# A change to a kernel

A Trainium2 kernel in raw Bass. Each change is traced through the code before it is run; then its result is given, and at the end why.

## The inputs

From the reference program:

~~~python
D_MODEL = 1024
BATCH = 1
SEQ = 1024
DEPTH = 2
CHUNK = 64
HEAD_DIM = 64
A_HEADS = 8
A_KV_HEADS = 2
A_GROUP = A_HEADS // A_KV_HEADS
A_WINDOW = 128
A_LEFT_CHUNKS = A_WINDOW // CHUNK - 1
ROPE_THETA = 500000.0
ROT_DIM = HEAD_DIM // 4
B_HEADS = 8
B_LEFT_CHUNKS = 8
MAX_REL = 128
N_REL = 2 * MAX_REL + 1
A_Q = A_HEADS * HEAD_DIM
A_KV = A_KV_HEADS * HEAD_DIM
B_W = B_HEADS * HEAD_DIM
QKV_WIDTH = A_Q + 2 * A_KV + 3 * B_W
MIX_WIDTH = A_Q + B_W
QKV_SPLITS = (A_Q, A_Q + A_KV, A_Q + 2 * A_KV, A_Q + 2 * A_KV + B_W, A_Q + 2 * A_KV + 2 * B_W)
D_FF = 2816
CONV_W = 3
PLE_DIM = 256
EPS = 1e-6
NEG_INF = -1e30
kernel_name = "hybrid_swa_sink_chunk_relpos_convffn_ple"
_drawn_inputs = setup_inputs
def setup_inputs(seed: int = 0) -> dict:
    key = jax.random.key(seed)
    ks = jax.random.split(key, 20)
    f32 = jnp.float32
    nrm = lambda k, shape, scale: jax.random.normal(k, shape, f32) * scale
    gain = lambda k, shape: 1.0 + 0.02 * jax.random.normal(k, shape, f32)
    return {
        "x": nrm(ks[0], (BATCH, SEQ, D_MODEL), 1.0),
        "p": nrm(ks[1], (DEPTH, BATCH, SEQ, PLE_DIM), 1.0),
        "attn_norm": gain(ks[2], (DEPTH, D_MODEL)),
        "w_qkv": nrm(ks[3], (DEPTH, D_MODEL, QKV_WIDTH), D_MODEL ** -0.5),
        "a_q_norm": gain(ks[4], (DEPTH, HEAD_DIM)),
        "a_k_norm": gain(ks[5], (DEPTH, HEAD_DIM)),
        "a_sinks": nrm(ks[6], (DEPTH, A_HEADS), 0.5),
        "b_q_norm": gain(ks[7], (DEPTH, HEAD_DIM)),
        "b_k_norm": gain(ks[8], (DEPTH, HEAD_DIM)),
        "b_rel_bias": nrm(ks[9], (DEPTH, N_REL, B_HEADS), 0.5),
        "w_o": nrm(ks[10], (DEPTH, MIX_WIDTH, D_MODEL), MIX_WIDTH ** -0.5),
        "ffn_norm": gain(ks[11], (DEPTH, D_MODEL)),
        "w_up": nrm(ks[12], (DEPTH, D_MODEL, 2 * D_FF), D_MODEL ** -0.5),
        "conv_w": nrm(ks[13], (DEPTH, CONV_W, 2 * D_FF), CONV_W ** -0.5),
        "conv_b": nrm(ks[14], (DEPTH, 2 * D_FF), 0.02),
        "w_down": nrm(ks[15], (DEPTH, D_FF, D_MODEL), D_FF ** -0.5),
        "ple_norm": gain(ks[16], (DEPTH, D_MODEL)),
        "w_ple_gate": nrm(ks[17], (DEPTH, D_MODEL, D_MODEL), D_MODEL ** -0.5),
        "w_ple_proj": nrm(ks[18], (DEPTH, PLE_DIM, D_MODEL), PLE_DIM ** -0.5),
    }
def setup_inputs(seed=0):
    import zlib
    import numpy as np
    out = dict(_drawn_inputs(seed))
    spreads = {}
    factors = {'attn_norm': 8.0,
     'a_q_norm': 8.0,
     'a_k_norm': 8.0,
     'a_sinks': 8.0,
     'b_q_norm': 8.0,
     'b_k_norm': 8.0,
     'ffn_norm': 3.129,
     'conv_b': 3.12,
     'ple_norm': 47.288}
    for name, (base, spread) in spreads.items():
        noise = np.random.default_rng([zlib.crc32(name.encode()), seed]).standard_normal(out[name].shape)
        drawn = base * np.exp(spread * noise) if base else spread * noise
        out[name] = __import__('jax').numpy.asarray(drawn.astype(out[name].dtype))
    for name, factor in factors.items():
        out[name] = (out[name] * factor).astype(out[name].dtype)
    return out
~~~

## The kernel

This version passes the check below. Parts that the changes do not touch are left out, as marked.

~~~python
import concourse.bass as bass
from concourse import mybir
from contextlib import ExitStack
DEPTH, SEQ, D_MODEL = 2, 1024, 1024
P = 128
TT = SEQ // P
KT = D_MODEL // P
HD = 64
A_HEADS, A_KV, B_HEADS = 8, 2, 8
A_GROUP = A_HEADS // A_KV
A_Q, A_K, A_V = 0, 512, 640
B_Q, B_K, B_V = 768, 1280, 1792
# ... lines 13 to 25 left out
UNITS = 2 * FFN_GROUPS
# ... lines 27 to 42 left out
D_TARGETS = {2: (("C21", 1), ("C22", -1)), 5: (("C11", -1), ("C12", 1)), 3: (("C12", 1), ("C22", 1)),
             4: (("C11", 1), ("C21", 1)), 7: (("C11", 1),), 1: (("C11", 1), ("C22", 1)), 6: (("C22", 1),)}
D_BANKS = ((0, 1, 2, 6), (3, 4, 5, 7))
STEPS_OF = (LEFT + 1) // 2
BATCHES, ADDS = 7 * STEPS_OF, 48
VROWS = {5: 0, 2: 1, 1: 2, 6: 3, 7: 4, 4: 5, 3: 6}
TAIL = STEPS_OF - 1
PRODUCTS, COPIES, COMBINED, SUMS = 7 * UNITS - 3, 4 * UNITS - 3, 3 * UNITS, 4 * (UNITS - 1)
MADE = ("S3", "S1", "S2", "S4")
SUM_ORDER = (("S3", 0), ("S1", 0), ("S3", 1), ("S2", 0), ("S1", 1), ("S2", 1), ("S4", 0), ("S4", 1))
HIGH_ORDER = (("S3", 0), ("S1", 0), ("S3", 1), ("S1", 1), ("S2", 0), ("S2", 1), ("S4", 0), ("S4", 1))
LOW_ORDER = (("S1", 0), ("S1", 1), ("S2", 0), ("S2", 1), ("S3", 0), ("S3", 1), ("S4", 0), ("S4", 1))
RING_AT = {2: 0, 3: 1, 7: 2, 4: 3, 1: 4, 5: 5, 6: 6}
BLOCKS, BLOCK_RING = ("B11", "B12", "B21", "B22"), (6, 3, 7, 4)
FIRST, MIDDLE, LAST = (1, 2, 5, 6, 7, 3), (1, 2, 5, -4, 6, 3, 7), (5, 2, -4, 1, 3, 6, 7, 4)
HALF_ONE_DONE, ROWS_ONE_DONE, BLOCKS_DONE = 1, 2, 4
HS_VECTOR, HS_SCALAR = (0, 2, 4, 5, 6, 7), (1, 3)
XSTEPS = 2 * KT
SECOND_ORDER = (0, 1, 4, 5, 2, 3, 6, 7)
CONSTS = 16 * 6
FILLS = B_FILLS + A_FILLS
XFILLS = 5 * KT
NORMS, STEPS = 4, 5
def products_of(u):
    return BLOCKS if u == 0 else FIRST if u == 1 else LAST if u == UNITS - 1 else MIDDLE
def step_k(n):
    return n if n < KT else SECOND_ORDER[n - KT]
def products_before(u):
    return 7 * u - 4 if u >= 2 else 4 * u
def product_number(u, p):
    if p == 4 and u == 0:
        return products_before(2) - 3
    if p == 4 and u < UNITS - 1:
        u, p = u + 1, -4
    return products_before(u) + products_of(u).index(p) + 1
def copy_number(u, what):
    if u == 1 and what == "before":
        return 3
    order = {BLOCKS: ("own",), FIRST: ("s1", "s5", "s2"), MIDDLE: ("s1", "s5", "before", "s2"),
             LAST: ("s5", "before", "s1", "s2", "own")}[products_of(u)]
    return (4 * (u - 1) if u >= 2 else u) + order.index(what) + 1
def combined_number(u, what):
    return 3 * u + ("C11", "C12", "C22").index(what) + 1
def tap_number(u, j):
    return 2 * u + (1 if j else 2)
def batch_product(b):
    return D_ORDER[b // STEPS_OF]
def batch_tiles(b):
    first = b % STEPS_OF * 2
    return first, min(2, LEFT - first)
def loads_of(b):
    return sum(x % 4 == b % 4 and x != TAIL for x in range(b + 1))
def loads_in_layer(b):
    return sum(x % 4 == b % 4 and x != TAIL for x in range(BATCHES))
def adds_through(n):
    return 4 * sum(len(D_TARGETS[p]) for p in D_ORDER[:n])
def gate_number(u, j):
    return u // 2 * 2 + (1 if j else 2)
def window(kind, t):
    if kind == "B":
        return P * min(5, t + 1), 0
    return (WIN_A, HD) if t else (P, P)
def key_tiles(kind, t):
    if kind == "B":
        return [(j, max(0, t - 4) + j) for j in range(min(5, t + 1))]
    return [(0, t - 1), (1, t)] if t else [(1, 0)]
def fills(kind, head):
    q, k = ([(x, half, b) for half in range(2)] for x, b in (("q", head % 2), ("k", kv(kind, head + (kind == "A")))))
    if kind == "B" and head == 0:
        return [(x, half, 0) for half in range(2) for x in ("k", "q")]
    if kind == "B" or head == 0:
        return [("k", half, kv(kind, head)) for half in range(2)] + q
    return q + k if (head + 1) % A_GROUP == 0 and head + 1 < A_HEADS else q
def fill_number(kind, head):
    return sum(len(fills(kind, x)) for x in range(head))
def fills_behind(kind, heads, n):
    t = n % TT
    if kind == "B":
        return [(n // TT + 1, f) for f in {0: (0, 1), 1: (2,), 2: (3,)}.get(t, ())]
    head = n // TT + 2
    return [(head, f) for f in {2: (0,), 4: (1,), 6: (2, 3)}.get(t, ()) if head < heads and f < len(fills(kind, head))]
# ... lines 124 to 127 left out
def trunk(nc, x, p_cols, w_qkv, w_o, w_up, w_down, w_gate, w_proj, norm_cols, conv_cols,
          a_gains, a_sinks, b_cols, bias_rows, ident_in, cos_in, sin_in, out):
    F, R = mybir.dt.float32, mybir.dt.float32r
# ... lines 131 to 133 left out
    with ctx:
# ... lines 135 to 230 left out
        kept = sb("kept", [P, 3, HALF], F, r1)
# ... lines 232 to 266 left out
        ps = ctx.enter_context(nc.psum_tensor("ps", [P, 8, HALF], F))
# ... lines 268 to 274 left out
        def variant(name, sums=False):
            if name in ("A12", "S4"):
                return (sum_two if sums else x_two)[:, ("A12", "S4").index(name)]
            if name in ("S2", "A21"):
                return (sum_one if sums else x_one)[:, 0]
            return (sum_four if sums else x_four)[:, ("A11", "S1", "S3", "A22").index(name)]
# ... lines 281 to 367 left out
        s_hs_ready = sem("hs_ready")
# ... lines 369 to 413 left out
        s_kept = sem("kept")
        s_combined = sem("combined")
        s_tap = sem("tap")
# ... lines 417 to 424 left out
        s_ad_low = sem("ad_low")
        s_bd_sum = sem("bd_sum")
        s_bd_high = sem("bd_high")
        s_bd_low = sem("bd_low")
# ... lines 429 to 455 left out
        def _(sp):
# ... lines 457 to 466 left out
            with sp.Fori(0, DEPTH) as L:
# ... lines 468 to 524 left out
                    next_unit(i, 2, 3)
                def load_variant(b):
                    first, n = batch_tiles(b)
                    sp.dma_start(ad_part(b, 1, True),
                                 v_rows[first:first + n, VROWS[batch_product(b)]].rearrange("g p n -> p g n")) \
                        .then_inc(ad_loaded[b % 4], 16)
                def batch_done(b):
                    sp.wait_ge(s_d_used, L * 7 * STEPS_OF + (b + 1))
                    settled(sp)
                def load_down(name, k):
                    n, cols = min(2, LEFT - 2 * k), int(name[2]) - 1
                    first = ((int(name[1]) - 1) * LEFT + 2 * k) * P
                    sp.dma_start(wd(name, k), tiled(w_down[ds(L, 1), first:first + n * P, cols * HALF:(cols + 1) * HALF])) \
                        .then_inc(wd_loaded[name][k], 16)
                def last_unit(p):
                    sp.wait_ge(s_u_done, L * PRODUCTS + product_number(UNITS - 1, p))
                    settled(sp)
                sp.wait_ge(s_u_low, L * PRODUCTS + product_number(UNITS - 2, 3))
                settled(sp)
                store_variants(0, 0, FFN_GROUPS - 2)
                load_variant(0)
                last_unit(5)
                for k in range(4):
                    load_down("B11", k)
                last_unit(1)
                load_variant(1)
                for k in (4, 5):
                    load_down("B11", k)
                last_unit(6)
                load_variant(2)
                load_variant(3)
                for b in range(4, BATCHES):
                    batch_done(b - 4)
                    if b != TAIL:
                        load_variant(b)
# ... lines 560 to 567 stand in the diff
                        load_down("B22", 2 * b - 7)
                    if b == 7:
                        store_variants(0, 0, FFN_GROUPS - 1)
                    if b == 8:
                        sp.wait_ge(s_v_stored, L * (48 * FFN_GROUPS) + 48 * FFN_GROUPS)
                        settled(sp)
                    if 8 <= b < 8 + STEPS_OF:
                        load_down("B12", b - 8)
                    if 14 <= b < 14 + STEPS_OF:
                        load_down("B21", b - 14)
                    if b == 28:
                        sp.dma_start(pT_raw[:, :, :], tiled(p_cols[ds(L, 1)])).then_inc(s_p_loaded, 16)
                for n in range(2):
                    cols = slice(n * HALF, (n + 1) * HALF)
                    load(P0 + 5 * n, 0, 0, rows2(P0 + 5 * n, HALF), tiled(w_proj[ds(L, 1), :, cols]))
                    for j in range(4):
                        load(P0 + 5 * n + 1 + j, 0, 0, rows2(P0 + 5 * n + 1 + j, HALF),
                             tiled(w_gate[ds(L, 1), 256 * j:256 * j + 256, cols]))
            out_rows = out.rearrange("b (t p) d -> p (b t) d", p=P)
            for t in range(TT):
                sp.wait_ge(s_gate_added, (DEPTH - 1) * 2 * TT + TT + t + 1 + C_GATE)
                sp.dma_start(out_rows[:, t, :], h[:, t, :]).then_inc(s_stored, 16)
            sp.wait_ge(s_stored, 16 * TT)
        @block.gpsimd
        def _(pool):
            passed[pool] = sem("pool_passed")
            nc.gpsimd.sem_inc(s_rope_step, C_ROPE)
            nc.gpsimd.memset(warm_in[:, :], 1.0).then_inc(s_warm_set, 1)
            nc.gpsimd.memset(w_raw[:, :, :], 0.0).then_inc(s_w_low_ready, C_LOW)
            nc.gpsimd.memset(qk_cols[:, DEPTH * 2:DEPTH * 2 + 1], -(HD ** -0.5))
            nc.gpsimd.memset(qk_cols[:, DEPTH * 2 + 1:DEPTH * 2 + 2], 1.0)
            pool.dma_start(ext_in[:, :], bias_rows).then_inc(s_ext_loaded, 16)
            pool.wait_ge(s_ext_loaded, 16)
            nc.gpsimd.tensor_scalar(ext_in[:, :], ext_in[:, :], -1.0, None, ALU.mult).then_inc(s_ext_negated, 1)
            pool.wait_ge(s_ext_negated, 1)
# ... lines 603 to 608 left out
            with pool.Fori(0, DEPTH) as L:
# ... lines 610 to 660 left out
                            .then_inc(s_kn_ready, 1)
                        if not first or b:
                            norm_copy(q_nat[:, b], i * 128 + (B_Q + b * HD), i * 2 + (B_Q // HD + b)) \
                                .then_inc(s_qn_ready, 1)
                        if first and b == 0:
                            pool.wait_ge(s_w_used, L * SLOTS + O0 + C_USED)
                        pool.wait_ge(s_head_done, L * 16 + i * 2 + (b + 1))
                        settled(pool)
                        nc.gpsimd.tensor_copy(v_nat[:, b], qkv[:, :, ds(i * 128 + (B_V + b * HD), HD)]) \
                            .then_inc(s_vn_ready, 1)
                copies(0, True)
                with pool.Fori(1, B_HEADS // 2) as i:
                    copies(i, False)
                for hd in range(A_HEADS):
                    before = B_FILLS + fill_number("A", hd - 1) if hd else B_FILLS - 4
                    pool.wait_ge(s_fill_ready, L * FILLS + (before + C_FILL))
                    for x, half, b in fills("A", hd):
                        if half == 0 and x == "k":
                            norm_copy(k_nat[:, b], A_K + b * HD, A_K // HD + b).then_inc(s_kn_ready, 1)
                        elif half == 0:
                            norm_copy(q_nat[:, b], hd * HD, hd).then_inc(s_qn_ready, 1)
                for j in range(7):
                    low(O0 + j + 1)
                def unit(i, c, u, sums_at):
                    order = products_of(u)
                    number = L * SUMS + i * (4 * c) + 4 * (u - 1)
                    done = L * PRODUCTS + i * (7 * c) + products_before(u)
                    b11, b12, b21, b22 = (weights(u, x) for x in ("B11", "B12", "B21", "B22"))
                    def t2():
                        pool.wait_ge(s_u_sum, number + 2)
                        nc.gpsimd.tensor_tensor(weight_of(u, 6), b22, weight_of(u, 5), ALU.subtract).then_inc(s_u_sum, 1)
                    def t4():
                        pool.wait_ge(s_u_sum, number + 3)
                        if u > 1:
                            pool.wait_ge(s_u_low, L * PRODUCTS + i * (7 * c) + product_number(u - 1, 4))
# ... lines 696 to 701 stand in the diff
                    for n, p in enumerate(order):
                        if n == sums_at[0]:
                            t2()
                        if n == sums_at[1]:
                            t4()
                        at = ring(abs(p))
                        pool.wait_ge(s_u_high, done + (n + 1))
                        nc.gpsimd.tensor_tensor(at[:, 1, :].rearrange("p (k n) -> p k n", k=4),
                                                weight_of(u - 1 if p < 0 else u, abs(p)),
                                                at[:, 0, :].bitcast(F).rearrange("p (k n) -> p k n", k=4),
                                                ALU.subtract).then_inc(s_u_low, 1)
                for n in range(2):
                    pool.wait_ge(s_u_high, L * PRODUCTS + n + 1)
                    nc.gpsimd.tensor_tensor(block_split(n, 1), weights(0, BLOCKS[n]), block_split(n, 0).bitcast(F),
                                            ALU.subtract).then_inc(s_u_low, 1)
                unit(0, 0, 1, (2, 4))
                with pool.Fori(0, U_LOOP) as i:
                    for u in (2, 3):
                        unit(i, 2, u, (2, 4))
                unit(0, 0, UNITS - 2, (2, 4))
                unit(0, 0, UNITS - 1, (0, 3))
                for slot in range(P0, SLOTS):
                    low(slot)
        @block.scalar
        def _(act):
            passed[act] = sem("act_passed")
            act.wait_ge(s_warm_set, 1)
            nc.scalar.sem_inc(s_qkv_copied, C_COPIED)
            def table(function):
                nc.scalar.activation(warm_out[:, :], warm_in[:, :], function)
            act.wait_ge(s_first_loaded, 32)
            with act.Fori(0, DEPTH) as L:
                def high(slot, c=0, i=0):
                    act.wait_ge(raw_loaded[slot % 2], L * RAW_DMAS + i * (8 * c) + 16 * (slot // 2 + 1))
                    act.wait_ge(s_w_used, L * SLOTS + i * c + (slot + 1))
# ... lines 737 to 927 left out
                for t in range(TT // 2, TT):
                    square(t)
                norm_root(2, slice(TT // 2, TT))
                step_high(4)
                step_copy(4)
                block_high(2)
                block_high(3)
                def variant_high(name, half):
                    act.wait_ge(s_variant_sum, L * 8 + SUM_ORDER.index((name, half)) + 1)
                    if name == "S1":
                        act.wait_ge(s_xfill, L * XFILLS + 4 * KT)
                    if name == "S4":
                        act.wait_ge(s_variant_low, L * 8 + LOW_ORDER.index(("S1", 1)) + 1)
                    if name == "S2":
                        act.wait_ge(s_u_done, L * PRODUCTS + ROWS_ONE_DONE)
                    k = slice(2 * half, 2 * half + 2)
                    nc.scalar.activation(variant(name)[:, 0, k], sum_of(name)[:, k], ACT.Copy) \
                        .then_inc(s_variant_high, 1)
                def keep(i, c, u, what, p, follows, free):
                    act.wait_ge(s_u_done, L * PRODUCTS + i * (7 * c) + product_number(u, p))
                    if u > 1:
                        act.wait_ge(s_combined, L * COMBINED + i * (3 * c) + combined_number(u - 1, free))
                    nc.scalar.activation(kept[:, ("s1", "s2", "s5").index(what), :], bank_of(u, p), ACT.Copy) \
                        .then_inc(s_kept, 1)
                def keep_s1(i, c, u):
                    keep(i, c, u, "s1", 1, 6, "C11")
                def keep_s2(i, c, u):
                    keep(i, c, u, "s2", 6, 7, "C12")
                def keep_s5(i, c, u):
                    keep(i, c, u, "s5", 5, 3, "C22")
                def copy_c21(i, c, u):
                    act.wait_ge(s_u_done, L * PRODUCTS + i * (7 * c) + product_number(u, 4))
                    if u >= 2:
                        act.wait_ge(s_conv_done, L * (2 * UNITS) + i * (2 * c) + tap_number(u - 2, 0))
                    nc.scalar.activation(c_up[u % 2][:, 0, HALF:], bank_of(u, 4), ACT.Copy).then_inc(s_kept, 1)
                def tap(i, c, u, j):
                    m = i * (c // 2) + (u // 2 + j * LEFT + u % 2 * FT)
                    if j:
                        act.wait_ge(s_combined, L * COMBINED + i * (3 * c) + combined_number(u, "C22"))
                    else:
                        act.wait_ge(s_combined, L * COMBINED + i * (3 * c) + combined_number(u, "C11"))
                        what = (u, "own") if u in (0, UNITS - 1) else (u + 1, "before")
                        act.wait_ge(s_kept, L * COPIES + i * (4 * c) + copy_number(*what))
                    if u == UNITS - 1:
                        if j:
                            act.wait_ge(s_v_stored, L * (48 * FFN_GROUPS) + 48 * (u // 2))
                    elif u and (u % 2 == 0) == bool(j):
                        prior = (u, 1) if u % 2 else (u - 1, 0)
                        act.wait_ge(s_silu_done, L * PAIRS + i * c + gate_number(*prior))
                    elif u or not j:
                        prior = (u - 1, 0) if u % 2 else (u, 1)
                        act.wait_ge(s_conv_done, L * (2 * UNITS) + i * (2 * c) + tap_number(*prior))
                    settled(act)
                    nc.scalar.activation(conv_at(u, j), c_up[u % 2][:, j, :], ACT.Identity,
                                         bias=ccols[:, ds(L * (8 * FT) + m + 3 * 2 * FT, 1)],
                                         scale=ccols[:, ds(L * (8 * FT) + m + 2 * 2 * FT, 1)]).then_inc(s_tap, 1)
                def silu(i, c, u, j):
                    if u % 2:
                        act.wait_ge(s_conv_done, L * (2 * UNITS) + i * (2 * c) + tap_number(u, j))
                        if 1 < u < UNITS - 1 and j:
                            act.wait_ge(s_v_stored, L * (48 * FFN_GROUPS) + i * (24 * c) + 48 * (u // 2))
                        nc.scalar.activation(hc_g[:, j, :], conv_at(u, j), ACT.Silu).then_inc(s_silu_done, 1)
                def unit(i, c, u):
                    unit_high(i, c, u, 3)
                    tap(i, c, u - 1, 1)
                    keep_s1(i, c, u)
                    unit_high(i, c, u, 4)
                    unit_high(i, c, u, 5)
                    silu(i, c, u - 1, 1)
                    keep_s5(i, c, u)
                    unit_high(i, c, u, 6)
                    copy_c21(i, c, u - 1)
                    tap(i, c, u - 1, 0)
                    unit_high(i, c, u + 1, 0)
                    keep_s2(i, c, u)
                    unit_high(i, c, u + 1, 1)
                    silu(i, c, u - 1, 0)
                    unit_high(i, c, u + 1, 2)
# ... lines 1006 to 1011 left out
                def bd_high(b):
                    p, k = batch_product(b), b % STEPS_OF
                    if len(D_WEIGHTS[p]) == 1:
                        act.wait_ge(wd_loaded[D_WEIGHTS[p][0]][k], L * 16 + 16)
                        if b >= 3:
                            act.wait_ge(s_d_used, L * 7 * STEPS_OF + (b - 3 + 1))
                        else:
                            act.wait_ge(s_u_done, L * PRODUCTS + product_number(UNITS - 1, (3, 6, 4)[b]))
                    else:
                        act.wait_ge(s_bd_sum, L * (BATCHES - 2 * STEPS_OF) + (b - 2 * STEPS_OF + 1))
                    nc.scalar.activation(bd_part(b, 0), weight_source(b), ACT.Copy).then_inc(s_bd_high, 1)
                for n in range(5, XSTEPS):
                    step_high(n)
                    step_copy(n)
                    if n in (6, 8, 10):
                        unit_high(0, 0, 1, (6, 8, 10).index(n))
                    if n == XSTEPS - 2:
                        variant_high("S3", 0)
                variant_high("S1", 0)
                variant_high("S3", 1)
                act.wait_ge(s_u_done, L * PRODUCTS + HALF_ONE_DONE)
                act.wait_ge(s_variant_sum, L * 8 + SUM_ORDER.index(("S2", 0)) + 1)
                for j in range(2):
                    nc.scalar.activation(c_up[0][:, j, 0:HALF], ps[:, 4 + j, :], ACT.Copy).then_inc(s_combined, 1)
                variant_high("S1", 1)
                variant_high("S2", 0)
                variant_high("S2", 1)
                unit_high(0, 0, 1, 3)
                act.wait_ge(s_u_done, L * PRODUCTS + BLOCKS_DONE)
                nc.scalar.activation(c_up[0][:, 0, HALF:], ps[:, 6, :], ACT.Copy).then_inc(s_kept, 1)
                nc.scalar.activation(c_up[0][:, 1, HALF:], ps[:, 7, :], ACT.Copy).then_inc(s_combined, 1)
                keep_s1(0, 0, 1)
                unit_high(0, 0, 1, 4)
                variant_high("S4", 0)
                unit_high(0, 0, 1, 5)
# ... lines 1047 to 1057 stand in the diff
                unit(0, 0, UNITS - 2)
                last = UNITS - 1
                unit_high(0, 0, last, 3)
                tap(0, 0, last - 1, 1)
                keep_s5(0, 0, last)
                unit_high(0, 0, last, 4)
                unit_high(0, 0, last, 5)
                copy_c21(0, 0, last - 1)
                tap(0, 0, last - 1, 0)
                unit_high(0, 0, last, 6)
                keep_s1(0, 0, last)
                unit_high(0, 0, last, 7)
                keep_s2(0, 0, last)
                for b in range(2):
                    ad_high(b)
                    bd_high(b)
                tap(0, 0, last, 1)
                copy_c21(0, 0, last)
                tap(0, 0, last, 0)
                for b in range(2, BATCHES):
                    ad_high(b)
                    bd_high(b)
                    if b in (2, 3):
                        silu(0, 0, last, 3 - b)
                    if b == 34:
                        act.wait_ge(s_p_loaded, L * 16 + 16)
                        for k in range(2):
                            nc.scalar.activation(pT[:, k, 0, :], pT_raw[:, k, :], ACT.Copy).then_inc(s_p_high, 1)
                act.wait_ge(s_d_used, L * 7 * STEPS_OF + (BATCHES - 2))
                high(P0)
                act.wait_ge(s_d_used, L * 7 * STEPS_OF + BATCHES)
                high(P0 + 1)
                for n in range(2):
                    for t in range(TT):
                        if t < ROW:
# ... lines 1093 to 1119 left out
        def _(dve):
# ... lines 1121 to 1131 left out
            with dve.Fori(0, DEPTH) as L:
# ... lines 1133 to 1328 left out
                def scale_tiles(tiles):
                    for t in tiles:
                        nc.vector.tensor_scalar(scaled_tile(t), h[:, t, :], h_rstd[:, t:t + 1], None, ALU.mult) \
                            .then_inc(s_hs_ready, 1)
# ... lines 1333 to 1336 left out
                def variant_sum(name, half):
# ... lines 1338 to 1345 left out
                    elif name == "S2":
                        dve.wait_ge(s_variant_sum, L * 8 + SUM_ORDER.index(("S1", half)) + 1)
                        dve.wait_ge(s_u_done, L * PRODUCTS + ROWS_ONE_DONE)
                        one, other, op = sum_of("S1")[:, k], quarter("A11", 2 * half), ALU.subtract
                    else:
                        dve.wait_ge(s_variant_sum, L * 8 + SUM_ORDER.index(("S2", half)) + 1)
                        one, other, op = quarter("A12", 2 * half), sum_of("S2")[:, k], ALU.subtract
                    nc.vector.tensor_tensor(sum_of(name)[:, k], one, other, op).then_inc(s_variant_sum, 1)
                def variant_low(name, half):
                    dve.wait_ge(s_variant_high, L * 8 + HIGH_ORDER.index((name, half)) + 1)
# ... lines 1356 to 1365 left out
                scale_tiles(HS_VECTOR[:2])
# ... lines 1367 to 1377 left out
                scale_tiles(HS_VECTOR[2:4])
# ... lines 1379 to 1385 left out
                scale_tiles(HS_VECTOR[4:])
# ... lines 1387 to 1408 left out
                def combine(i, c, u, what, p, part, into):
                    dve.wait_ge(s_u_done, L * PRODUCTS + i * (7 * c) + product_number(u, p))
                    dve.wait_ge(s_kept, L * COPIES + i * (4 * c) + copy_number(u, part))
                    nc.vector.tensor_tensor(into, bank_of(u, p), kept[:, ("s1", "s2", "s5").index(part), :],
                                            ALU.add).then_inc(s_combined, 1)
                def c11(i, c, u):
                    if u % 2 and u > 1:
                        dve.wait_ge(s_v_stored, L * (48 * FFN_GROUPS) + i * (24 * c) + 48 * (u // 2))
                    combine(i, c, u, "C11", 2, "s1", c_up[u % 2][:, 0, 0:HALF])
                def c12(i, c, u):
                    combine(i, c, u, "C12", 3, "s2", c_up[u % 2][:, 1, 0:HALF])
                def c22(i, c, u):
                    combine(i, c, u, "C22", 7, "s5", c_up[u % 2][:, 1, HALF:])
                def conv(i, c, u, j):
                    m = i * (c // 2) + (u // 2 + j * LEFT + u % 2 * FT)
                    src, at = c_up[u % 2][:, j, :], conv_at(u, j)
                    dst = at if u % 2 else hc_a[:, j, :]
                    number = L * (2 * UNITS) + i * (2 * c) + tap_number(u, j)
                    dve.wait_ge(s_tap, number)
                    nc.vector.scalar_tensor_tensor(
                        out=at[:, 1:], in0=src[:, :SEQ - 1], scalar=ccols[:, ds(L * (8 * FT) + m + 2 * FT, 1)],
                        in1=at[:, 1:], op0=ALU.mult, op1=ALU.add).then_inc(s_conv_mid, 1)
                    if u >= 2 and u % 2 == 0:
                        dve.wait_ge(s_gated, L * PAIRS + i * c + gate_number(u - 2, j))
                    dve.wait_ge(s_conv_mid, number)
                    if u % 2 == 0:
                        nc.vector.tensor_copy(dst[:, 0:2], at[:, 0:2])
                    nc.vector.scalar_tensor_tensor(
                        out=dst[:, 2:], in0=src[:, :SEQ - 2], scalar=ccols[:, ds(L * (8 * FT) + m, 1)],
                        in1=at[:, 2:], op0=ALU.mult, op1=ALU.add).then_inc(s_conv_done, 1)
# ... lines 1439 to 1456 left out
                def unit(i, c, u):
                    conv(i, c, u - 1, 1)
                    c11(i, c, u)
                    gate(i, c, u - 1, 1)
                    conv(i, c, u - 1, 0)
                    c12(i, c, u)
                    gate(i, c, u - 1, 0)
                    c22(i, c, u)
                    act_sums(i, c, u - 1)
                def bd_sum(b):
                    p, k = batch_product(b), b % STEPS_OF
                    if len(D_WEIGHTS[p]) == 2:
                        one, other = D_WEIGHTS[p]
                        dve.wait_ge(wd_loaded[one][k], L * 16 + 16)
                        dve.wait_ge(wd_loaded[other][k], L * 16 + 16)
                        dve.wait_ge(s_d_used, L * 7 * STEPS_OF + (b - 3 + 1))
                        nc.vector.tensor_tensor(bd_part(b, 1, True), wd(one, k), wd(other, k),
                                                ALU.subtract if p in D_MINUS else ALU.add).then_inc(s_bd_sum, 1)
                def ad_low(b):
                    dve.wait_ge(s_ad_high, L * 7 * STEPS_OF + (b + 1))
                    nc.vector.tensor_tensor(ad_part(b, 1), ad_part(b, 1, True), ad_part(b, 0).bitcast(F),
                                            ALU.subtract).then_inc(s_ad_low, 1)
                def bd_low(b):
                    dve.wait_ge(s_bd_high, L * 7 * STEPS_OF + (b + 1))
                    nc.vector.tensor_tensor(bd_part(b, 1), weight_source(b), bd_part(b, 0).bitcast(F),
                                            ALU.subtract).then_inc(s_bd_low, 1)
                def add_product(n, t):
                    p = D_ORDER[n]
                    if t < 3:
                        dve.wait_ge(s_d_full, L * 21 + (3 * n + t + 1))
                    else:
                        dve.wait_ge(s_d_used, L * 7 * STEPS_OF + STEPS_OF * (n + 1))
                    for name, sign in D_TARGETS[p]:
                        half, cols = int(name[1]) - 1, int(name[2]) - 1
                        tile = 4 * half + t
                        if n < 2 and tile % 2 == 0:
                            dve.wait_ge(h_loaded[tile // 2], L * 32 + 32)
                        hc = h[:, tile, cols * HALF:(cols + 1) * HALF]
                        if n:
# ... lines 1496 to 1502 stand in the diff
                unit(0, 0, UNITS - 2)
                last = UNITS - 1
                conv(0, 0, last - 1, 1)
                conv(0, 0, last - 1, 0)
                c11(0, 0, last)
                c12(0, 0, last)
# ... lines 1509 to 1518 stand in the diff
                        gate(0, 0, last, 1)
                        conv(0, 0, last, 0)
                    if b == 3:
                        gate(0, 0, last, 0)
                        dve.wait_ge(s_gated, L * PAIRS + PAIRS)
                        dve.wait_ge(s_d_used, L * 7 * STEPS_OF + 2)
                        nc.vector.tensor_tensor(ad_part(TAIL, 1, True)[:, 0, :], hc_g[:, 0, HALF:], hc_g[:, 1, HALF:],
                                                ALU.add).then_inc(s_tail_sum, 1)
                    if b == 4:
                        dve.wait_ge(s_tail_sum, L + 1)
                        act_sums(0, 0, last)
                    if b >= STEPS_OF and b % STEPS_OF < 4:
                        add_product(b // STEPS_OF - 1, b % STEPS_OF)
                    if b == 36:
                        for k in range(2):
                            dve.wait_ge(s_p_high, L * 2 + k + 1)
                            nc.vector.tensor_tensor(pT[:, k, 1, :], pT_raw[:, k, :], pT[:, k, 0, :].bitcast(F),
                                                    ALU.subtract).then_inc(s_p_low, 1)
                for t in range(4):
                    add_product(6, t)
                x_low(4 * KT, 2)
                norm_squares(2, TT // 2)
                dve.wait_ge(s_squares, L * 2 * TT + 2 * TT)
                norm_factors(3, 4)
                for n in range(2):
                    for t in range(TT):
                        g = L * 2 * TT + (n * TT + t + 1)
                        dve.wait_ge(s_gate_sig, g)
                        nc.vector.tensor_tensor(gate_s[:, t % 2, :], gate_s[:, t % 2, :], pp[:, t, :], ALU.mult) \
                            .then_inc(s_gate_mul, 1)
                        dve.wait_ge(s_gate_mul, g)
                        hc = h[:, t, n * HALF:(n + 1) * HALF]
                        nc.vector.tensor_tensor(hc, gate_s[:, t % 2, :], hc, ALU.add).then_inc(s_gate_added, 1)
        @block.tensor
        def _(pe):
# ... lines 1554 to 1557 left out
            with pe.Fori(0, DEPTH) as L:
# ... lines 1559 to 1743 left out
                def step_fill(n):
                    if n == 0:
                        pe.wait_ge(s_hs_scalar_ready, L * len(HS_SCALAR) + len(HS_SCALAR))
                        pe.wait_ge(s_hs_ready, L * len(HS_VECTOR) + 2)
                    if n == KT:
                        pe.wait_ge(s_hs_ready, L * len(HS_VECTOR) + len(HS_VECTOR))
# ... lines 1750 to 1802 left out
                def unit(i, c, u):
                    for n, p in enumerate(products_of(u)):
                        v, q = (u - 1, 4) if p < 0 else (u, p)
                        pe.wait_ge(s_u_low, L * PRODUCTS + i * (7 * c) + (products_before(u) + n + 1))
                        kept_at, combined_at = L * COPIES + i * (4 * c), L * COMBINED + i * (3 * c)
                        if q == 1 and u == 1:
                            pe.wait_ge(s_xraw, L * XSTEPS + XSTEPS)
                        if u == 1 and q in (2, 5):
                            pe.wait_ge(s_combined, combined_at + combined_number(0, "C11" if q == 2 else "C12"))
                        if q == 1 and u >= 2:
                            pe.wait_ge(s_kept, kept_at + copy_number(u - 1, "before"))
                        if q == 2 and u >= 2:
                            pe.wait_ge(s_combined, combined_at + combined_number(u - 2, "C11"))
                        if q == 5 and u >= 2:
                            pe.wait_ge(s_combined, combined_at + combined_number(u - 2, "C12"))
                        if q in (6, 3, 7):
                            pe.wait_ge(s_kept, kept_at + copy_number(u, {6: "s1", 3: "s5", 7: "s2"}[q]))
                        if q == 4:
                            pe.wait_ge(s_combined, combined_at + combined_number(v, "C22"))
                        xs, at, dst = variant(operand[q]), ring(q), bank_of(v, q)
                        for k in range(4):
                            if k % 2 == 0 and u == 1 and operand[q] in MADE:
                                pe.wait_ge(s_variant_low, L * 8 + LOW_ORDER.index((operand[q], k // 2)) + 1)
                            wh, wl = (at[:, x, k * P:(k + 1) * P] for x in range(2))
                            nc.tensor.matmul(dst, wh, xs[:, 0, k], start=k == 0 and q in (1, 2, 5), stop=False,
                                             skip_group_check=True)
                            nc.tensor.matmul(dst, wh, xs[:, 1, k], start=False, stop=False, skip_group_check=True)
                            mm = nc.tensor.matmul(dst, wl, xs[:, 0, k], start=False, stop=k == 3, skip_group_check=True)
                        mm.then_inc(s_u_done, 1)
                def down(b):
                    n, k = b // STEPS_OF, b % STEPS_OF
                    tiles = batch_tiles(b)[1]
                    if b == 0:
                        pe.wait_ge(s_kept, L * COPIES + copy_number(UNITS - 1, "before"))
                        pe.wait_ge(s_combined, L * COMBINED + combined_number(UNITS - 2, "C22"))
                        pe.wait_ge(s_conv_done, L * (2 * UNITS) + tap_number(UNITS - 2, 0))
                    if b == STEPS_OF:
                        pe.wait_ge(s_kept, L * COPIES + copy_number(UNITS - 1, "own"))
                        pe.wait_ge(s_combined, L * COMBINED + combined_number(UNITS - 1, "C22"))
# ... lines 1842 to 1856 left out
                unit(0, 0, 1)
                with pe.Fori(0, U_LOOP) as i:
                    for u in (2, 3):
                        unit(i, 2, u)
                unit(0, 0, UNITS - 2)
                unit(0, 0, UNITS - 1)
# ... lines 1863 to 1865 left out
                for n in range(2):
                    slot = P0 + 5 * n
                    slot_ready(slot)
                    for t in range(TT):
                        if n:
                            pe.wait_ge(s_gate_sig, L * 2 * TT + t + 1)
                        elif t in D_BANKS[0]:
                            pe.wait_ge(s_d_added, L * ADDS + (adds_through(6) + D_BANKS[0].index(t) + 1))
# ... lines 1874 to 1924 left out
~~~

## The check

Each version is built for the chip and then run in the instruction-level simulator with its race detector on. The run must end, and the outputs must be finite and agree with the reference within bounds. A version can fail by a data race, a semaphore race, a deadlock, NaN or inf, wrong values, a read of memory that it has not written, or a refusal by the build. The simulator fills memory that was never written with NaN and refuses most reads of bytes that still belong to an earlier tile.

## Change 1, to the kernel above

~~~diff
--- before.py
+++ after.py
@@ -560,8 +560,8 @@
                     if b == 4:
                         load_down("B22", 0)
                         load_down("B22", 1)
-                    if b in (4, 5):
-                        for t in range(4, TT) if b == 4 else range(4):
+                    if b in (5, 9):
+                        for t in range(4, TT) if b == 5 else range(4):
                             sp.dma_start(h[:, t, :], h_spill[t]).then_inc(h_loaded[t // 2], 16)
                     if b in (5, 6):
                         load_down("B22", 2 * b - 8)
@@ -696,6 +696,8 @@
                         nc.gpsimd.tensor_tensor(weight_of(u, 4), b21, weight_of(u, 6), ALU.subtract).then_inc(s_u_sum, 1)
                     pool.wait_ge(u_loaded[u % 2], L * (16 * UNITS) + i * (16 * c) + 32 * (u // 2 + 1))
                     pool.wait_ge(s_u_low, done)
+                    if u == 1:
+                        pool.wait_ge(s_hs_ready, L * len(HS_VECTOR) + len(HS_VECTOR))
                     nc.gpsimd.tensor_tensor(weight_of(u, 7), b22, b12, ALU.subtract).then_inc(s_u_sum, 1)
                     pool.wait_ge(s_u_sum, number + 1)
                     nc.gpsimd.tensor_tensor(weight_of(u, 5), b12, b11, ALU.subtract).then_inc(s_u_sum, 1)
@@ -1047,11 +1049,11 @@
                 variant_high("S4", 1)
                 tap(0, 0, 0, 1)
                 keep_s5(0, 0, 1)
-                tap(0, 0, 0, 0)
                 unit_high(0, 0, 2, 0)
                 keep_s2(0, 0, 1)
                 unit_high(0, 0, 2, 1)
                 unit_high(0, 0, 2, 2)
+                tap(0, 0, 0, 0)
                 with act.Fori(0, U_LOOP) as i:
                     for u in (2, 3):
                         unit(i, 2, u)
@@ -1496,7 +1498,11 @@
                             dve.wait_ge(s_d_added, L * ADDS + adds_through(n))
                         nc.vector.tensor_tensor(hc, hc, d_bank(n, t), ALU.add if sign > 0 else ALU.subtract) \
                             .then_inc(s_d_added, 1)
-                unit(0, 0, 1)
+                c11(0, 0, 1)
+                c12(0, 0, 1)
+                c22(0, 0, 1)
+                conv(0, 0, 0, 1)
+                conv(0, 0, 0, 0)
                 with dve.Fori(0, U_LOOP) as i:
                     for u in (2, 3):
                         unit(i, 2, u)
@@ -1509,10 +1515,10 @@
                 c22(0, 0, last)
                 dve.wait_ge(s_combined, L * COMBINED + combined_number(last, "C12"))
                 for b in range(BATCHES):
+                    ad_low(b)
+                    bd_low(b)
                     if b + 1 < BATCHES:
                         bd_sum(b + 1)
-                    ad_low(b)
-                    bd_low(b)
                     if b == 1:
                         conv(0, 0, last, 1)
                     if b == 2:
~~~

### Trace

1. Hunks, in order.
   - SP: the `h` reload moves from b = 4, 5 to b = 5, 9 (`h`, `h_spill`, `h_loaded`).
   - Pool: unit 1 gains a wait on `s_hs_ready` before `weight_of(u, 7)`.
   - ACT: `tap(0, 0, 0, 0)` moves below `keep_s2` and three `unit_high` calls (`s_tap`, the `conv_at` buffer).
   - DVE: `unit(0, 0, 1)` becomes c11, c12, c22, conv(0,1), conv(0,0) (`c_up`, `kept`, PSUM banks, `s_combined`, `s_conv_done`).
   - DVE down loop: `bd_sum(b + 1)` moves behind `ad_low(b)` and `bd_low(b)`.

2. Reload counts. 2816/128 = 22 tiles, LEFT is 11, `STEPS_OF` is 6. Each `h_loaded[t // 2]` still gets two DMAs, 32 per layer, and the reader waits for `L * 32 + 32`, so a partial count cannot pass.

3. Can the later reload deadlock? At b = 9 SP waits `s_d_used` >= 6, needing PE batches 0 to 5. DVE first calls `add_product(0, 0)` at b = 6, after `ad_low(5)` and `bd_low(5)`. At b = 8 SP waits for `s_v_stored`; the last `act_sums` ran at DVE b = 4. So SP reaches b = 9 even if DVE stands at b = 6 wanting tile 0. `D_ORDER` is not printed, but either half works. The overwrite of `h` comes later than before, so earlier users of that memory have more time.

4. Pool wait. `len(HS_VECTOR)` is 6 and `scale_tiles` is called on slices 2 + 2 + 2, all DVE increments, so the target L*6+6 is reachable. PE already demands the same value at step KT. Pool waits `s_u_low >= 4` just before, covering unit 0's blocks. The calls precede `c11` on DVE; a dependence of them on Pool's unit 1 is not visible. The wait only adds order.

5. DVE unit 1: what was dropped? `gate(0, ..)` and `act_sums(0)`. Their bodies are left out. `silu` acts only for odd u, and `gate_number(0, j)` equals `gate_number(1, j)`, so a real gate on unit 0 would have waited on a pair not yet formed. The dropped calls do nothing visible for an even unit.

6. ACT and DVE cycle? `tap(0,0)` has u = 0, j = 0, prior (0,1): it waits `s_conv_done` >= 1, from conv(0,1). That conv now follows c12 and c22. `FIRST` is 1, 2, 5, 6, 7, 3. Product 7 needs kept 4 (s2), product 3 needs kept 3 (s5). ACT runs `tap(0,1)`, `keep_s5`, `unit_high(2,0)`, `keep_s2` before `tap(0,0)`, so unit 1 finishes without it. With the tap left in its old place, `keep_s2` would stand behind conv(0,1) and a cycle would form; the ACT move breaks it. conv(0,1) needs `s_tap` 1, already issued. Then `tap(0,0)` gives 2, conv(0,0) gives conv_done 2, and `tap(1,1)` waits prior (0,0) = 2. The `unit_high` body is left out, but its inputs are weights and ring slots.

7. Does `s_combined` mix increments? ACT supplies 1, 2, 3, then DVE 4, 5, 6. c11 waits kept >= 2, which is `keep_s1`, behind ACT's third combined increment. ScalarE is strict FIFO by the Trainium skill's PSUM page, so 4 cannot precede 3. The order c11, c12, c22 keeps `combined_number`.

8. Lost order for `c_up[1]`: c11 formerly stood behind conv(0,1), hence `s_tap` 1. That tap lies before `keep_s5` and implies nothing about products beyond 1. It touches `c_up[0]` and `conv_at`, not `c_up[1]`. c11 still waits product 2 and kept s1.

9. `c_up[0]` reuse: conv(0,0) reads row 0; c11(2) overwrites half of it after conv(1,1), which waits for `tap(1,1)`, and that tap waits for conv(0,0). `copy_c21(2)` waits `tap_number(0, 0)` = 2. Covered.

10. PSUM. c22 reads product 7's bank: product 7 follows `keep_s2` through kept 4, and `-4` in unit 2 waits combined 6. c12 reads after product 3, which follows `keep_s5`. ACT and DVE are ordered on each of these banks.

11. Down loop. `bd_sum(12)` is the first two-weight batch, now at the end of DVE b = 11's lows. ACT `bd_high(12)` follows `bd_high(11)`, which needs no later sum. `bd_sum(b+1)` still waits `s_d_used` >= b-1, guarding the slot of batch b-2. At b = 2 `ad_low(2)` needs ACT past `tap(last, 0)`, which waits on no conv of the last unit. The final trip skips the sum.

12. Weighing: no fault is reached. The riskiest change is c22 ahead of conv(0,1); it is closed by the ACT move of `tap(0, 0, 0, 0)` behind `keep_s2(0, 0, 1)`. The remaining doubt is aliasing in the omitted lines. The forecast is a pass.

Verdict before the run: it passes the check (chance of passing: 83 in 100).

### Result

The version passed the check. It also gave the right result on a Trainium2 chip.

## Why change 1 passed

A near version failed with a data race:

~~~text
PsumBankConflict: PSUM bank conflict (core 0): PE WRITE(ps) and the earlier DVE READ(ps) both use PSUM bank 3, partitions 0-31, and nothing orders them: the earlier instruction is DVE instruction #598 and engine PE is only synchronized with DVE instructions through #597.
Prior Instruction I-6615 : DVE TensorTensor wait:S[kept]>=R[DVE_tmp_6612] out=[dt.float32@c_up1_set+1536:[[2048, 128], [1, 512]]] in=[dt.float32@ps_set+1536:[[4096, 128], [1, 512]], dt.float32@kept_set+1024:[[1536, 128], [1, 512]]] op=AluOpType.add  update:S[combined]++1
[cut]
~~~

From that version to this one:

~~~diff
--- before.py
+++ after.py
@@ -83,5 +83,5 @@
     return (4 * (u - 1) if u >= 2 else u) + order.index(what) + 1
 def combined_number(u, what):
-    return 3 * u + (("C11", "C22", "C12") if u == 1 else ("C11", "C12", "C22")).index(what) + 1
+    return 3 * u + ("C11", "C12", "C22").index(what) + 1
 def tap_number(u, j):
     return 2 * u + (1 if j else 2)
@@ -966,5 +966,5 @@
                     m = i * (c // 2) + (u // 2 + j * LEFT + u % 2 * FT)
                     if j:
-                        act.wait_ge(s_combined, L * COMBINED + i * (3 * c) + combined_number(u, "C12" if u == 1 else "C22"))
+                        act.wait_ge(s_combined, L * COMBINED + i * (3 * c) + combined_number(u, "C22"))
                     else:
                         act.wait_ge(s_combined, L * COMBINED + i * (3 * c) + combined_number(u, "C11"))
@@ -1500,6 +1500,6 @@
                             .then_inc(s_d_added, 1)
                 c11(0, 0, 1)
+                c12(0, 0, 1)
                 c22(0, 0, 1)
-                c12(0, 0, 1)
                 conv(0, 0, 0, 1)
                 conv(0, 0, 0, 0)
~~~

The new straight-line block runs `c11`, `c12`, `c22`, the same order as `unit`. This matters because the waits for unit 1 are reused by the loop: `unit(i, 2, u)` with u = 2 evaluates `combined_number(1, "C22")` for product -4 and adds `i * (3 * c)`. One formula thus serves unit 1 and later odd units.

In the passing version C11, C12, C22 of unit 1 are increments 4, 5, 6, and on trip i = 1 the wait is 6 + 6 = 12. That is exactly unit 3's `c22` (10, 11, 12).

The near version ran `c22` before `c12` in unit 1 and renumbered only `u == 1`. Trip 0 was right (5), but trip 1 waited for 11, which is unit 3's `c12`.

The message fits. The unordered read writes `c_up1_set+1536` (row 1, second half, so C22), adds `kept_set+1024` (s5) and reads bank 3, while PE is synchronised only through #597, one instruction earlier. The trip and the PE product are not named: product -4 on a later trip is likely.

The Trainium skill's PSUM page makes a TensorE write beside a VectorE read of one bank and quadrant a hardware error.

The deadlock risk is closed separately: `tap(0, 0, 0, 0)` now follows `keep_s2(0, 0, 1)`, so `keep_s2`, which `c12` and `c22` need through products 7 and 3, does not stand behind a tap that waits for conv(0,1), itself now behind `c12` and `c22`.

The trace in hindsight. The forecast was right. Step 6 closed the deadlock: ACT issues `keep_s2` before the tap that needs conv(0,1). Steps 7 and 10 closed the PSUM risk with combined 4, 5, 6 and the wait for 6, but checked only unit 1; they did not run trip 1, where the reused formula gives 12 and unit 3's `c22` is also 12. That is the place where the near version broke.

Step 5 rested on the left-out bodies of `gate` and `act_sums`, and step 12 left aliasing in omitted lines open. Both runs, simulator and chip, speak for those dropped calls being harmless here.

To carry over. When reordering increments in an unrolled first unit, evaluate every number function that the loop also calls with that unit's literal index, on a later trip too, and check that the wait still names the last reader of the bank.
